# A change to a kernel

A Trainium2 kernel in raw Bass. Each change is traced through the code before it is run; then its result is given, and at the end why.

## The inputs

From the reference program:

~~~python
D_MODEL = 1024
BATCH = 1
SEQ = 256
DEPTH = 1
DEC_BATCH = 1
DEC_SEQ = 1024
PAST_LEN = 256
GRID_W = 64
ROPE_THETA = 10000.0
NORM_EPS = 1e-6
MLA_HEADS = 4
QK_NOPE = 128
QK_ROPE = 64
V_HEAD = 128
Q_LORA = 384
KV_LORA = 256
MLA_WIDTH = MLA_HEADS * V_HEAD
SSM_HEADS = 8
SSM_HEAD_DIM = 64
SSM_WIDTH = SSM_HEADS * SSM_HEAD_DIM
SSM_GROUPS = 2
D_STATE = 128
D_CONV = 3
CHUNK = 128
CONV_DIM = SSM_WIDTH + 2 * SSM_GROUPS * D_STATE
MIX_WIDTH = MLA_WIDTH + SSM_WIDTH
IN_WIDTH = Q_LORA + KV_LORA + QK_ROPE + SSM_WIDTH + CONV_DIM + 2 * SSM_HEADS
D_FF = -(-8 * D_MODEL // (3 * 256)) * 256
Q_BLOCK = 128
kernel_name = "hybrid_mla_ssd_prefix_dit_step"
_drawn_inputs = setup_inputs
def setup_inputs(seed: int = 0) -> dict:
    key = jax.random.key(seed)
    ks = iter(jax.random.split(key, 32))
    nrm = lambda shape, s=1.0: jax.random.normal(next(ks), shape, jnp.float32) * s
    gain = lambda shape: 1.0 + 0.1 * jax.random.normal(next(ks), shape, jnp.float32)
    u = jax.random.uniform(next(ks), (DEPTH, 2, SSM_HEADS), jnp.float32)
    dt0 = jnp.exp(u * (math.log(0.1) - math.log(0.001)) + math.log(0.001))
    dt_bias = dt0 + jnp.log(-jnp.expm1(-dt0))
    a_log = jnp.log(jax.random.uniform(next(ks), (DEPTH, 2, SSM_HEADS), jnp.float32, 1.0, 16.0))
    return {
        "x_prompt": nrm((BATCH, SEQ, D_MODEL)),
        "x_sample": nrm((DEC_BATCH, DEC_SEQ, D_MODEL)),
        "cache_ckv": nrm((DEC_BATCH, DEPTH, PAST_LEN, KV_LORA)),
        "cache_krope": nrm((DEC_BATCH, DEPTH, PAST_LEN, QK_ROPE)),
        "state_ssm": nrm((DEC_BATCH, DEPTH, 2, SSM_HEADS, SSM_HEAD_DIM, D_STATE), 0.1),
        "c": nrm((DEC_BATCH, D_MODEL)),
        "c_ctx": nrm((D_MODEL,)),
        "w_mod": nrm((DEPTH, D_MODEL, 6 * D_MODEL), D_MODEL ** -0.5),
        "b_mod": nrm((DEPTH, 6 * D_MODEL), 0.01),
        "g_pre_mix": gain((DEPTH, D_MODEL)),
        "g_post_mix": gain((DEPTH, D_MODEL)),
        "w_in": nrm((DEPTH, D_MODEL, IN_WIDTH), D_MODEL ** -0.5),
        "g_q": gain((DEPTH, Q_LORA)),
        "w_uq": nrm((DEPTH, Q_LORA, MLA_HEADS * (QK_NOPE + QK_ROPE)), Q_LORA ** -0.5),
        "g_kv": gain((DEPTH, KV_LORA)),
        "w_ukv": nrm((DEPTH, KV_LORA, MLA_HEADS * (QK_NOPE + V_HEAD)), KV_LORA ** -0.5),
        "conv_w": nrm((DEPTH, D_CONV, CONV_DIM), D_CONV ** -0.5),
        "conv_b": nrm((DEPTH, CONV_DIM), 0.01),
        "dt_bias": dt_bias,
        "a_log": a_log,
        "d_skip": gain((DEPTH, SSM_HEADS)),
        "g_ssm_out": gain((DEPTH, SSM_WIDTH)),
        "w_out": nrm((DEPTH, MIX_WIDTH, D_MODEL), MIX_WIDTH ** -0.5),
        "g_pre_ffn": gain((DEPTH, D_MODEL)),
        "g_post_ffn": gain((DEPTH, D_MODEL)),
        "w_gate": nrm((DEPTH, D_MODEL, D_FF), D_MODEL ** -0.5),
        "w_up": nrm((DEPTH, D_MODEL, D_FF), D_MODEL ** -0.5),
        "w_down": nrm((DEPTH, D_FF, D_MODEL), D_FF ** -0.5),
    }
def setup_inputs(seed=0):
    import zlib
    import numpy as np
    out = dict(_drawn_inputs(seed))
    spreads = {}
    factors = {'cache_ckv': 5.022,
     'cache_krope': 8.0,
     'b_mod': 3.304,
     'g_q': 8.0,
     'conv_b': 4.158,
     'd_skip': 22.349,
     'state_ssm': 53.891}
    for name, (base, spread) in spreads.items():
        noise = np.random.default_rng([zlib.crc32(name.encode()), seed]).standard_normal(out[name].shape)
        drawn = base * np.exp(spread * noise) if base else spread * noise
        out[name] = __import__('jax').numpy.asarray(drawn.astype(out[name].dtype))
    for name, factor in factors.items():
        out[name] = (out[name] * factor).astype(out[name].dtype)
    return out
~~~

## The kernel

This version passes the check below. Parts that the changes do not touch are left out, as marked.

~~~python
import itertools
from contextlib import ExitStack
import concourse.bass as bass
from concourse import mybir
P = 128
F32 = mybir.dt.float32
F32R = mybir.dt.float32r
BF16 = mybir.dt.bfloat16
ALU = mybir.AluOpType
ACT = mybir.ActivationFunctionType
AX_X = mybir.AxisListType.X
D = 1024
KD = D // P
N_LAT, N_PROMPT, N_CACHE = 1024, 256, 256
T = N_LAT + N_PROMPT
NT = T // P
NT_LAT = N_LAT // P
BLOCKS = [(0, 512), (512, 512), (1024, 256)]
EPS = 1e-6
HEADS, NOPE, ROPE, VD = 4, 128, 64, 128
# ... lines 21 to 23 left out
NKEY = T + N_CACHE
# ... lines 25 to 27 left out
FT = D_FF // P
HT, TH, TC, FH = NT // 2, T // 2, T // 4, FT // 2
# ... lines 30 to 40 left out
MOD_W = 256
# ... lines 42 to 49 left out
        self.eng, self.sem, self.n = eng, sem, 0
# ... lines 51 to 53 left out
    def wait(self, back=0):
# ... lines 55 to 60 left out
        self.nc, self.dram, self.outs, self.sems, self.old, self.home = nc, dram, outs, [], [], {}
# ... lines 62 to 70 left out
    def sem(self, name):
        self.sems.append(self.nc.alloc_semaphore(name=name))
        return self.sems[-1]
# ... lines 74 to 82 left out
def flat(ap):
    return ap.rearrange("p a b -> p (a b)")
# ... lines 85 to 89 left out
        self.L, self.xn, self.banks, self.full = L, xn, banks, full
        self.hi, self.lo, self.a, self.s = hT_hi, hT_lo, scale_col, shift_col
        self.transposed, self.modulated, self.rounded, self.h_ready = (
            L.sem(f"n1_{n}") for n in ("transposed", "modulated", "rounded", "h_ready"))
# ... lines 94 to 96 left out
        t0, w = BLOCKS[b][0] // P, BLOCKS[b][1] // P
# ... lines 98 to 124 left out
        self.xn, self.junk = xn, junk
        self.ssq, self.ms, self.rstd = (small[:, i * NT:(i + 1) * NT] for i in range(3))
# ... lines 127 to 154 left out
        self.L, self.raw, self.hi, self.lo, self.banks, self.psC, self.rows = L, raw, hi, lo, banks, psC, rows
        self.loaded = [L.sem(f"m1_w_loaded{i}") for i in range(KD)]
        self.half_loaded = L.sem("m1_half_loaded")
        self.hi_ready, self.lo_ready, self.product, self.row_ready, self.turned, self.col_ready, self.scaled = (
            L.sem(f"m1_{n}") for n in ("w_hi", "w_lo", "product", "row_ready", "turned", "col_ready", "scaled"))
    def load(self, eng, k):
        half = KD // 2 * MOD_W
# ... lines 162 to 208 left out
        both = slice(k, k + KD + 1, KD)
        L = self.L
# ... lines 211 to 219 left out
        self.L, self.first, self.last, self.banks, self.depth, self.slots = L, first, last, banks, depth, slots
# ... lines 221 to 223 left out
        self.gate = L.sb(st, f"{tag}_gate", [2, 2, MOD_W])
        self.psM = L.ps(st, f"{tag}_psM", [P, banks, 512])
        self.psC = L.ps(st, f"{tag}_psC", [P, 512])
        self.loaded = [L.sem(f"{tag}_w_loaded{i}") for i in range(depth)]
        self.row_out = [L.own_sem(f"{tag}_row_out{i}") for i in range(2)]
        self.hi_ready, self.lo_ready, self.product, self.row_ready, self.turned, self.col_ready = (
            L.sem(f"{tag}_{n}") for n in ("w_hi", "w_lo", "product", "row_ready", "turned", "col_ready"))
# ... lines 231 to 300 left out
def split3(pe, out, w_hi, w_lo, x_hi, x_lo, first, last, onto=False):
    pe.matmul(out, w_hi, x_hi, start=first, stop=False, skip_group_check=onto)
    pe.matmul(out, w_hi, x_lo, start=False, stop=False, skip_group_check=onto)
    return pe.matmul(out, w_lo, x_hi, start=False, stop=last, skip_group_check=onto)
def load_landed(L, sp, rows, c):
    chunk, b = slice(c * P, (c + 1) * P), c // 4
# ... lines 307 to 313 left out
        raw = L.sb(st, "win_raw", [P, 2, KD, P])
# ... lines 315 to 330 left out
        def at(name, home, skip, shape, dt=F32):
            return nc.alloc_sbuf_tensor_at(name, shape, dt, offset=L.home[home] + skip)
# ... lines 333 to 342 left out
        ss, ms, rs = (at(f"y_{n}", "conv_acc", 4384 + 64 * k, [P, NT]) for k, n in enumerate(("ss", "ms", "rs")))
        sf = at("sf", "cond_st", 0, [P, 2, SW])
        L.rows = in_hi
        L.table = at("rope_table", "hT_lo", 6 * T * 4, [P, T])
        L.wq_raw = at("wq_raw", "hT_lo", 7 * T * 4, [P, KQ, 256])
        L.wk_raw = at("wk_raw", "hT_lo", 7 * T * 4 + KQ * 1024, [P, KKV, P])
        L.wv_raw = at("wv_raw", "cache_in", 4096, [P, KKV, 256])
        L.early = [L.home["hT_hi"], L.home["hT_hi"] + 4 * T * 4, L.home["hT_lo"] + 6 * T * 4, L.home["hT_lo"] + 7 * T * 4,
                   L.home["hT_lo"] + 7 * T * 4 + KQ * 1024, L.home["cache_in"] + 4096]
# ... lines 352 to 362 left out
        first = FirstMod(L, lambda k: staged[:, :, k, 0:KD // 2 * MOD_W], (mod.hi[:, 0, :, :], spare_hi[:]),
                         (mod.lo[:, 0, :, :], spare_lo[:]), (mod.psM[:, 0, :], psP[:, 0, 1, :]), mod.psC, first_rows)
# ... lines 365 to 367 left out
        turn = Turn(L, L.xn, turn_bank, conv[:, 0:1024].rearrange("p (a n) -> p a n", a=2), L.hT_hi, L.hT_lo, L.scale1,
                    L.mod[:, 0:KD, :])
# ... lines 370 to 381 left out
        L.w_early, L.cache_in, L.kr_in = (L.own_sem("at_" + n) for n in ("w_early", "cache_in", "kr_in"))
        L.q_in, L.kv_in = ([L.own_sem(f"at_{n}_in{b}") for b in range(3)] for n in ("q", "kv"))
        L.mix_stored, L.fin_out = mix_stored, fin_out
# ... lines 385 to 399 left out
        da, u, up = e, lw, cq
# ... lines 401 to 404 left out
        psD, psE = mod.psC[:, MOD_W:512], mod.psM[:, 0, MOD_W:512]
# ... lines 406 to 421 left out
        after = lambda m: MODS.get(number.get(m), ())[len(midway(m)):]
# ... lines 423 to 430 left out
        chunk = lambda c: slice(c * P, (c + 1) * P)
# ... lines 432 to 438 left out
        psF = psP[:].rearrange("p a b n -> p (a b) n")
# ... lines 440 to 1259 left out
    ORDER = (0, 1, 4, 5, 6, 7, 2, 3)
# ... lines 1261 to 1263 left out
        self.L = L
        at = lambda name, skip, shape, dt=F32: L.nc.alloc_sbuf_tensor_at(name, shape, dt, offset=L.o_v + skip)
        self.first, self.second = at("wo_first", 20480, [P, 11, D], F32R), at("wo_second", 71680, [P, 5, D], F32R)
# ... lines 1267 to 1270 left out
        self.hi, self.lo, self.mixS_loaded, self.mix_hi, self.mix_lo = (
            L.own_sem("op_" + n) for n in ("w_hi", "w_lo", "s0_loaded", "m0_hi", "m0_lo"))
# ... lines 1273 to 1296 left out
def phase_attention(L):
# ... lines 1298 to 1300 left out
    with ExitStack() as st:
# ... lines 1302 to 1305 left out
        v_hi, v_lo = (L.sb(st, f"v_{n}", [P, NKEY // P, 2, VD], F32R) for n in ("hi", "lo"))
        q_hi, q_lo = (L.sb(st, f"q_{n}", [P, T], F32R) for n in ("hi", "lo"))
        qr, prob = L.qr, L.prob
        prod = L.sb(st, "q_prod", [P, T])
# ... lines 1310 to 1318 left out
        S = flat(psS[:])
# ... lines 1320 to 1594 left out
        def _(pe):
            def project(h, kind, only=None):
                for b, n, i in of_kind(h, kind):
# ... lines 1598 to 1612 left out
                    elif kind == "v":
                        for j in range(2):
                            ks = slice((c0 + j) * P, (c0 + j + 1) * P)
# ... lines 1616 to 1626 left out
            def scores(u, piece):
                t = units[u][1]
                last = piece == len(pieces(u)) - 1
# ... lines 1630 to 1633 left out
                if t == 0:
                    _, first, _ = of_kind(h, "q")[0]
# ... lines 1636 to 1642 left out
                for col, k0, w in pieces(u)[piece:piece + 1]:
                    out, ks = S[:, col:col + w], slice(k0, k0 + w)
# ... lines 1645 to 1732 left out
def phase_mix_ffn(L):
    nc = L.nc
    L.next_phase()
    R = 3
    LATE = 5
    ORDER = [j for f in range(FH) for j in (f, f + FH)]
    NP = 7
    o_v = L.o_v
    def at(name, offset, shape, dt=F32):
        return nc.alloc_sbuf_tensor_at(name, shape, dt, offset=o_v + offset)
    SLOT = TH * 4
    o_raw, o_ring = 56 * SLOT, 56 * SLOT + 8192
    assert o_v + o_ring + 12288 + 4096 <= nc.sbuf_top, (o_v, nc.sbuf_base, nc.sbuf_top)
# ... lines 1746 to 1748 left out
    y = at("op_y", 108544, [P, 2, D])
# ... lines 1750 to 1755 stand in the diff
    slots = at("gv", 0, [P, 56, TH], F32R)
    raw0 = at("raw_gu", o_raw, [P, 2, 2, 512])
    wv = at("gu_ring", o_ring, [P, R, 2, 512], F32R)
    p1_first = at("first_p1", SLOT, [P, TH])
    t1_raw = at("first_t1", 48 * SLOT, [P, 4 * TH])[:]
    s1 = L.const[:, P:P + 512]
    def v_part(r, part):
        if r == 0:
            return slots[:, 52:56, :] if part else slots[:, 0:8:2, :]
        if r == 6:
            return slots[:, 48:52, :] if part else slots[:, 1:8:2, :]
        a = 8 * r + 4 * part
        return slots[:, a:a + 4, :]
    spot = lambda h, kk: L.hraw[:, h, kk, :, :, :].rearrange("p t k c -> p (t k c)")
    quarter = lambda h, kk: spot(h, kk).rearrange("p (i n) -> p i n", i=4)
    lot, lot2, lot3 = quarter(1, 0), quarter(0, 0), quarter(0, 1)
    g1 = [lot[:, 0, :], lot[:, 1, :], lot2[:, 0, :]]
# ... lines 1773 to 1779 stand in the diff
    o_late = 8 * SLOT + 35328
    late_h = at("d_hid_late", o_late, [P, LATE, 2, TH], F32R)
    late_w = at("d_w_late", o_late + LATE * 2 * SLOT, [P, LATE, 2, 512], F32R)
    b11, b22, b21, b12 = (at(f"d_{n}", 24 * SLOT + i * 22528, [P, FH, 512])
                          for i, n in enumerate(("b11", "b22", "b21", "b12")))
    rows = at("fi_rows", 0, [P, 2, D])
# ... lines 1786 to 1792 left out
    with ExitStack() as st:
        ps = L.ps(st, "psF", [P, 8, 512])
        psY = [ps[:, 0:2, :], ps[:, 2:4, :]]
        psT = ps[:, 4:6, :].rearrange("p a (k c) -> p (a k) c", c=P)
        psJ = flat(ps[:, 6:8, :])
        psA, psC, psD = (lambda c, i=i: ps[:, 2 * i + c, 0:TC] for i in (0, 1, 3))
        x_loaded = [L.sem(f"op_x_loaded{i}") for i in range(2)]
        s_loaded = [L.sem(f"op_s_loaded{i}") for i in range(2)]
        y_stored = [L.sem(f"op_y_stored{i}") for i in range(2)]
        gate_loaded = [L.sem(f"op_g_loaded{g}") for g in range(2)]
        (sq2, ms2_r, rs2_r, xn_r, m_hi_r, m_lo_r, w_half, done, sq, ms_op, rs_op, yt, y_op, nh_set,
         gate_r, turned, modulated, mod_b, paired, v0_hi, v0_lo) = (
            L.sem("op_" + n) for n in ("y_squared", "y_ms", "y_rstd", "xn", "m_hi", "m_lo", "w_half",
# ... lines 1806 to 1811 stand in the diff
             "u3_read", "c11", "c22", "c12", "silu1", "silu2", "hid1", "hid2", "hs_made", "hs_stored"))
        hr_loaded = [L.sem(f"dn_hid_loaded{i}") for i in range(3)]
        wd_loaded = [L.sem(f"dn_w_loaded{i}") for i in range(4)]
        b12_loaded = [L.sem(f"dn_b12_loaded{i}") for i in range(FH)]
        (h_hi, h_lo, w_hi, w_lo, t1_made, t2_made, t3_made, t4_made, dprod, ev_a, ev_d, v_made, c_done) = (
            L.sem("dn_" + n) for n in ("h_hi", "h_lo", "w_hi", "w_lo", "t1_made", "t2_made", "t3_made", "t4_made",
                                       "product", "copied", "added", "v_made", "c_done"))
        y_loaded = [L.sem(f"fi_y_loaded{i}") for i in range(2)]
        stored = [L.sem(f"fi_stored{i}") for i in range(3)]
        row_loaded, row_ready, sq_a, sq_b, mean_r, ms_r, rs_r, fi_yt, y_r = (L.sem("fi_" + n) for n in (
            "row_loaded", "row_ready", "sq_a", "sq_b", "mean", "ms", "rs", "scaled", "y"))
        block = st.enter_context(nc.Block())
        NQ = NP * FT
        NE = NP * FH
        q_of = lambda n, r: NP * n + r
        whole = lambda ap: ap.rearrange("p t k c -> p (t k c)")
        tokens = lambda ap: ap.rearrange("p t k c -> p k t c")
        hblock = lambda h, kk: L.hraw[:, h, kk, :, :, :]
# ... lines 1830 to 1838 stand in the diff
            return hblock(*((0, 0), (0, 1), (1, 0), None, (0, 0), (0, 1), (1, 1))[i])
# ... lines 1840 to 1845 left out
        def x_tile(t):
            if t < NT_LAT:
                return L.dram["x_sample"][t * P:(t + 1) * P, :]
            return L.dram["x_prompt"][(t - NT_LAT) * P:(t - NT_LAT + 1) * P, :]
        def mixes(t):
# ... lines 1851 to 1857 stand in the diff
            return ps[:, g % 8, :]
        def d_block(s):
            return (b11, b21, b22, b11, b11, b12, b21)[s]
# ... lines 1861 to 1867 left out
        def _(sp):
            def load_mix(t):
                if t >= 3:
                    sp.wait_ge(m_lo_r, 2 * t - 4)
                sp.dma_start(flat(mixS[:, t % 2, :, :]), L.mixS[t]).then_inc(s_loaded[t % 2], 16)
            def load_x(t):
                if t >= 2:
                    sp.wait_ge(turned, t - 1)
                sp.dma_start(xn[:, t % 2, :], x_tile(t)).then_inc(x_loaded[t % 2], 16)
            def store_y(t):
                sp.wait_ge(y_op, t + 1)
# ... lines 1879 to 1890 stand in the diff
                    sp.wait_ge(hs_stored, 16 * 7 * m)
# ... lines 1892 to 1904 left out
            sp.dma_start(gate_b[:], L.dram["b_mod"][:, c2].to_broadcast([P, D])).then_inc(gate_loaded[0], 16)
            sp.dma_start(gate_g[:], L.dram["g_post_mix"].to_broadcast([P, D])).then_inc(gate_loaded[0], 16)
            sp.wait_ge(wo.lo, KD)
            for g in range(2):
                sp.dma_start(gate_rows[:, g, :], L.gate_rows[g:g + 1, c2].to_broadcast([P, D])
                             ).then_inc(gate_loaded[g], 16)
            for t in range(NT):
                if 1 <= t < NT - 2:
# ... lines 1913 to 1918 stand in the diff
            L.clear_old()
# ... lines 1920 to 1925 left out
            def load_d(e):
                s, f = divmod(e, FH)
                if e == 0:
                    sp.wait_ge(prod, 2 * q_of(FT - 1, 2) + 2)
# ... lines 1930 to 1953 left out
            def store_out(t):
                sp.wait_ge(y_r, t + 1)
                dst = (L.outs["sample"][0, t * P:(t + 1) * P, :] if t < NT_LAT else
# ... lines 1957 to 1984 left out
        def _(act):
            def mix_hi(t):
                if t >= 2:
                    act.wait_ge(done, t - 1)
                act.wait_ge(s_loaded[t % 2], 16 * ((t + 1) // 2))
                for i, part in enumerate(mixes(t)):
                    act.activation(mix_part(t, 0, i), part, ACT.Copy).then_inc(m_hi_r, 1)
            def modulate(t):
                act.wait_ge(turned, t + 1)
                g = int(t >= NT_LAT)
                for k in range(KD // 2 if t == NT - 1 else KD):
                    op = act.activation(L.hraw[:, t // HT, k // 4, t % HT, k % 4, :], psT[:, k, :], ACT.Identity,
                                        bias=L.mod[:, 3 * KD + k, g:g + 1], scale=L.scale2[:, k, g:g + 1])
                op.then_inc(modulated, 1)
            def v0_high(u):
# ... lines 2000 to 2026 stand in the diff
                    act.wait_ge(gate_r, 4)
                elif q >= R:
                    act.wait_ge(prod, 2 * (q - R) + 2)
                act.activation(wv[:, q % R, 0, :], block_of(r, n), ACT.Copy).then_inc(wv_hi, 1)
            def sink(n, r, c, dst, copied):
                act.wait_ge(prod, 2 * q_of(n, r) + c + 1)
# ... lines 2033 to 2047 stand in the diff
                    if r == 0:
                        sink(n, 0, c, p1_first if n == 0 else g1[n % 3], p1_read)
                    elif r == 2:
                        sink(n, 2, c, g2[n % 3], u2_read)
                    elif r == 4:
                        sink(n, 4, c, up2, u3_read)
# ... lines 2054 to 2059 left out
            def highs(e):
# ... lines 2061 to 2068 left out
                act.activation(ring_h(e, 0), hr[:, e % 3, :], ACT.Copy).then_inc(h_hi, 1)
                if s < 3:
                    act.wait_ge(wd_loaded[e % 4], 16 * (e // 4 + 1))
                else:
                    act.wait_ge((t1_made, t2_made, t3_made, t4_made)[s - 3], f + 1)
# ... lines 2074 to 2091 stand in the diff
                for u in V0_AT.get(t, ()):
# ... lines 2093 to 2108 stand in the diff
                        gate1(n)
                    if n == FT - 1 and r >= 4:
                        highs(r - 4)
            gate2(FT - 1)
            def keep(s):
                for u in range(HT):
# ... lines 2115 to 2117 left out
                    dst = {0: acc_a, 2: acc_b, 3: acc_c}[s]
# ... lines 2119 to 2154 left out
        def _(dve):
            def mix_lo(t):
                dve.wait_ge(m_hi_r, 2 * t)
                for i, part in enumerate(mixes(t)):
                    dve.tensor_tensor(mix_part(t, 1, i), part, mix_part(t, 0, i).bitcast(F32), ALU.subtract
                                      ).then_inc(m_lo_r, 1)
            def gate_terms(g):
                dve.wait_ge(gate_loaded[g], (48, 16)[g])
                dve.tensor_tensor(gate_rows[:, g, :], gate_rows[:, g, :], gate_b[:], ALU.add).then_inc(gate_r, 1)
                dve.wait_ge(gate_r, 2 * g + 1)
                dve.tensor_tensor(gate_rows[:, g, :], gate_rows[:, g, :], gate_g[:], ALU.mult).then_inc(gate_r, 1)
                dve.wait_ge(gate_r, 2 * g + 2)
            def v0_low(u):
# ... lines 2168 to 2219 stand in the diff
                    if r == 1:
                        dve.wait_ge(p1_read, 2 * n + c + 1)
                        add_c(g1[n % 3], p1_first if n == 0 else g1[n % 3], psC, c, c11)
                    elif r == 4:
                        dve.wait_ge(u3_read, 2 * n + c + 1)
                        add_c(up2, up2, psD, c, c22)
                    elif r == 5:
                        dve.wait_ge(silu1, n + 1)
                        dve.tensor_tensor(g1[n % 3][:, chunk(c)], g1[n % 3][:, chunk(c)], psA(c), ALU.mult
                                          ).then_inc(hid1, 1)
                    elif r == 6:
                        dve.wait_ge(u2_read, 2 * n + c + 1)
                        add_c(g2[n % 3], g2[n % 3], psD, c, c12)
# ... lines 2233 to 2236 left out
            def pair_sum(m, i):
                a, b = (2 * m) % 3, (2 * m + 1) % 3
                if i == 0:
                    dve.wait_ge(hid1, 4 * m + 4)
                    dve.wait_ge(hid2, 2 * m + 2)
# ... lines 2242 to 2248 stand in the diff
                    ins = dve.tensor_tensor(hs[1], hs[0], g1[a], ALU.subtract)
                elif i == 2:
                    ins = dve.tensor_tensor(hs[2], g1[a], g2[a], ALU.subtract)
                else:
                    dve.wait_ge(hs_made, 4 * m + 2)
                    ins = dve.tensor_tensor(hs[3], g1[b], hs[1], ALU.subtract)
                ins.then_inc(hs_made, 1)
            def lows(e):
                s, f = divmod(e, FH)
                dve.wait_ge(h_hi, e + 1)
                dve.tensor_tensor(ring_h(e, 1), hr[:, e % 3, :], ring_h(e, 0).bitcast(F32), ALU.subtract
                                  ).then_inc(h_lo, 1)
                dve.wait_ge(w_hi, e + 1)
                dve.tensor_tensor(ring_w(e, 1), d_block(s)[:, f, :], ring_w(e, 0).bitcast(F32), ALU.subtract
# ... lines 2263 to 2288 stand in the diff
                dve.wait_ge(rs2_r, t + 1)
                dve.wait_ge(y_op, t + 1)
                dve.tensor_scalar(xn[:, s, :], y[:, s, :], rs2[:, t:t + 1], None, ALU.mult).then_inc(xn_r, 1)
                for u in V0_AT.get(t, ()):
# ... lines 2293 to 2301 stand in the diff
                                       L.mod[:, 3 * KD + k, 1:2], ALU.mult, ALU.add)
# ... lines 2303 to 2310 stand in the diff
                        t4()
# ... lines 2312 to 2321 stand in the diff
                        lows(r - 4)
            hidden2(FT - 1)
            for i in range(4):
                pair_sum(FH - 1, i)
            def weight_sum(s, f):
                if s == 2:
                    dve.wait_ge(b12_loaded[f], 16)
                    dve.tensor_tensor(b11[:, f, :], b12[:, f, :], b11[:, f, :], ALU.subtract).then_inc(t1_made, 1)
# ... lines 2330 to 2376 left out
            def finish(t):
# ... lines 2378 to 2381 left out
                for i, x in enumerate(((acc_d, acc_a)[late], (acc_b, acc_c)[late])):
                    half = slice(512 * i, 512 * i + 512)
# ... lines 2384 to 2415 left out
        def _(pe):
            def turn(t):
                pe.wait_ge(xn_r, t + 1)
                if t >= 1:
                    pe.wait_ge(modulated, t)
                for k in range(KD):
                    mm = pe.transpose(psT[:, k, :], xn[:, t % 2, k * P:(k + 1) * P], L.ident)
                mm.then_inc(turned, 1)
            for t in range(NT):
                if t == 0:
                    pe.wait_ge(wo.mix_lo, 2)
                else:
                    pe.wait_ge(m_lo_r, 2 * t)
                if t >= 2:
                    pe.wait_ge(yt, t - 1)
                order = wo.ORDER if t == 0 else range(KD)
                for k in order:
                    if t == 0:
                        pe.wait_ge(wo.lo, order.index(k) + 1)
                    for half in range(2):
                        cols = slice(half * 512, (half + 1) * 512)
                        mm = split3(pe, psY[t % 2][:, half, :], mix[:, t % 2, 0, k, :], mix[:, t % 2, 1, k, :],
# ... lines 2438 to 2444 stand in the diff
                for r in range(NP):
                    q = q_of(n, r)
                    pe.wait_ge(wv_lo, q + 1)
                    if n == 0:
# ... lines 2449 to 2461 stand in the diff
                            pe.wait_ge(c11, 2 * (n - 1) + c + 1)
# ... lines 2463 to 2468 left out
                        elif r == 5:
# ... lines 2470 to 2484 stand in the diff
                return split3(pe, d_bank(HT * s + u), ring_h(e, 0)[:, us], ring_h(e, 1)[:, us], ring_w(e, 0),
                              ring_w(e, 1), f == 0, f == f_last)
            def bank_free(g):
                if g < 6:
                    pe.wait_ge(hid1, 2 * FT)
                elif g < 8:
                    pe.wait_ge(c12, 2 * FT)
                else:
                    s, u = divmod(g - 8, HT)
                    if s in (0, 2, 3):
                        pe.wait_ge(ev_a, {0: 0, 2: 1, 3: 2}[s] * HT + u + 1)
                    else:
                        pe.wait_ge(ev_d, {1: 0, 4: 1, 5: 2}[s] * HT + u + 1)
# ... lines 2498 to 2512 left out
def hybrid_layer_kernel(nc, dram, outs):
    with ExitStack() as stack:
        L = Layer(nc, dram, outs)
        sb = L.sb
        L.const = sb(stack, "const", [P, N_CONST])
        L.ident = L.const[:, K_ID:K_ID + P]
        L.fold = L.const[:, K_FOLD:K_FOLD + P]
        L.cols = sb(stack, "cols", [P, N_COLS])
        L.mod = sb(stack, "mod", [P, 6 * KD, 2])
        L.scale1, L.scale2 = (sb(stack, f"scale{i}", [P, KD, 2]) for i in (1, 2))
        L.y1 = nc.dram_tensor("y1_scratch", (NT, P, D), F32, kind="Internal").ap()
        L.mixS = nc.dram_tensor("ssm_mix_scratch", (NT, P, SW), F32, kind="Internal").ap()
        L.u_s = nc.dram_tensor("u_scratch", (2, 16, T), F32, kind="Internal").ap()
        L.q_s = nc.dram_tensor("q_scratch", (KQ, P, T), F32, kind="Internal").ap()
        L.kv_s = nc.dram_tensor("kv_scratch", (KKV, P, NKEY), F32, kind="Internal").ap()
        L.kr_s = nc.dram_tensor("kr_scratch", (P, NKEY), F32, kind="Internal").ap()
        L.hv = nc.dram_tensor("hid_variants", (7, FH, P, TH), F32, kind="Internal").ap()
        L.gate_rows = nc.dram_tensor("gate_rows", (2, 6 * D), F32, kind="Internal").ap()
# ... lines 2531 to 2588 left out
    for half, where in enumerate((pos // 64, pos % 64)):
# ... lines 2590 to 2595 left out
def kernel(**inputs):
# ... lines 2597 to 2643 left out
        "w_gate": f_tiles(a["w_gate"][0]), "w_up": f_tiles(a["w_up"][0]), "w_down": a["w_down"][0].reshape(FT, P, D),
# ... lines 2645 to 2647 left out
    arrays, dram = {}, {}
    for name, v in dram_arrays.items():
        arrays[f"in_{name}"] = np.ascontiguousarray(v)
        dram[name] = nc.dram_tensor(f"in_{name}", v.shape, F32, kind="ExternalInput").ap()
    outs = {n: nc.dram_tensor(f"out_{n}", shape, F32, kind="ExternalOutput").ap() for n, shape in _OUTS}
# ... lines 2653 to 2655 left out
~~~

## The check

Each version is built for the chip and then run in the instruction-level simulator with its race detector on. The run must end, and the outputs must be finite and agree with the reference within bounds. A version can fail by a data race, a semaphore race, a deadlock, NaN or inf, wrong values, a read of memory that it has not written, or a refusal by the build. The simulator fills memory that was never written with NaN and refuses most reads of bytes that still belong to an earlier tile. The race detector takes semaphore waits and drains, with what follows from them, as order. Queue order serves between TensorE's matmuls and transposes, except in the row-tile case below; on another engine it does not order a compute instruction's write after an earlier compute instruction's read, whatever the distance. It also counts as data races, when nothing orders them, two engines on one PSUM bank and 32-partition quadrant, reads included; two matmuls from different row tiles of one tiling mode into one bank and quadrant; and two Pool instructions in which different Q7 cores both read or both write the same 16 partitions, the cores being counted from each operand's start partition. A wait on an engine's compute instruction covers its earlier compute instructions. Most reads of SBUF or PSUM bytes last written under another tensor's name are refused, padding included.

## Change 1, to the kernel above

~~~diff
--- before.py
+++ after.py
@@ -1750,6 +1750,7 @@
     xn = at("op_xn", 116736, [P, 2, D])
     gate_rows = at("op_rows", 124928, [P, 2, D])
     gate_b, gate_g = (at(f"op_{n}", o_raw + 16384 + i * 4096, [P, D]) for i, n in enumerate("bg"))
+    gate_odd = at("raw_gate_odd", o_ring + 12288, [P, 2, 512])
     smalls = L.cols[:, 0:6 * NT].rearrange("p (i t) -> p i t", i=6)
     ss, ms, rs, ss2, ms2, rs2 = (smalls[:, i, :] for i in range(6))
     nh = L.cols[:, 6 * NT:6 * NT + 1]
@@ -1773,7 +1774,7 @@
     g2 = [lot[:, 2, :], lot2[:, 1, :], lot2[:, 2, :]]
     up2 = lot[:, 3, :]
     hs = [lot3[:, i, :] for i in range(4)]
-    raws = [raw0, spot(1, 1)[:, 0:2 * D].rearrange("p (a b n) -> p a b n", a=2, b=2)]
+    raws = [(raw0[:, 0, :, :], raw0[:, 1, :, :]), (gate_odd[:], spot(1, 1)[:, 0:D].rearrange("p (b n) -> p b n", b=2))]
     hr = at("d_hid", 8 * SLOT, [P, 3, TH])
     hh = at("d_hid_ring", 8 * SLOT + 7680, [P, 3, 2, TH], F32R)
     wr = at("d_w_ring", 8 * SLOT + 23040, [P, 3, 2, 512], F32R)
@@ -1806,6 +1807,7 @@
                                        "product", "squared", "ms", "rstd", "scaled", "y", "nh_set", "gate",
                                        "turned", "modulated", "mod_b", "paired", "v0_hi", "v0_lo"))
         w_loaded = [L.sem(f"gu_w_loaded{i}") for i in range(2)]
+        gate_early = L.sem("gu_gate_early")
         (v_hi, v_lo, t_made, s_made, wv_hi, wv_lo, prod, p1_read, u2_read, u3_read, c11, c22, c12, silu1,
          silu2, hid1, hid2, hs_made, hs_stored) = (L.sem("gu_" + n) for n in (
              "v_hi", "v_lo", "t_made", "s_made", "wv_hi", "wv_lo", "product", "p1_read", "u2_read",
@@ -1830,9 +1832,10 @@
         chunk = lambda c: slice(c * TC, (c + 1) * TC)
         v_view = lambda i, part: v_part(i, part).rearrange("p k (t c) -> p k t c", c=P)
         def block_of(r, n):
-            raw = raws[n % 2]
-            return (raw[:, 0, 0, :], raw[:, 0, 1, :], raw[:, 0, 0, :], s1, raw[:, 1, 0, :], raw[:, 1, 1, :],
-                    raw[:, 0, 1, :])[r]
+            gate, up = raws[n % 2]
+            return (gate[:, 0, :], gate[:, 1, :], gate[:, 0, :], s1, up[:, 0, :], up[:, 1, :], gate[:, 1, :])[r]
+        def w_count(n):
+            return 32 * (n // 2 + 1) - 16 * (n % 2)
         def v_source(i):
             if i == 3:
                 return t1_raw.rearrange("p (t k c) -> p t k c", t=HT, k=4)
@@ -1851,7 +1854,17 @@
             return L.mixA[:, :, t * P:(t + 1) * P], mixS[:, t % 2, :, :]
         def mix_part(t, part, i):
             return mix[:, t % 2, part, 4 * i:4 * i + 4, :]
-        V0_AT = {5: (0,), 6: (1, 2), 7: (3,), 8: (4,)}
+        V0_AT = {3: (0, 1), 4: (2,), 5: (3,), 6: (4,)}
+        V_CUT = 3
+        def v_count(i, half=1):
+            return 1 if i == 1 else 2 * i - 2 + half
+        def v_half(i, half, ap):
+            if i == 1:
+                return ap
+            if i == 2:
+                return ap[:, :, (0, V_CUT)[half]:(V_CUT, HT)[half], :]
+            return ap[:, 2 * half:2 * half + 2, :, :]
+        k_half = lambda ap, half: ap[:, :, 2 * half:2 * half + 2, :]
         def v0_tile(u, part):
             return v_part(0, part)[:, :, u * P:(u + 1) * P]
         def d_bank(g):
@@ -1879,12 +1892,12 @@
                 sp.dma_start(L.y1[t], y[:, t % 2, :]).then_inc(y_stored[t % 2], 16)
             def load_w(n):
                 if n == 1:
-                    sp.wait_ge(v_lo, 7)
+                    sp.wait_ge(v_lo, v_count(6))
                 if n >= 2:
                     sp.wait_ge(wv_lo, q_of(n - 2, 6) + 1)
                 for i, w in enumerate(("w_gate", "w_up")):
-                    sp.dma_start(raws[n % 2][:, i, :, :].rearrange("p a n -> p (a n)"), L.dram[w][ORDER[n]]
-                                 ).then_inc(w_loaded[n % 2], 16)
+                    if (n, i) != (1, 0):
+                        sp.dma_start(flat(raws[n % 2][i]), L.dram[w][ORDER[n]]).then_inc(w_loaded[n % 2], 16)
             def store_pair(m):
                 n = 2 * m + 1
                 if m >= 1:
@@ -1913,6 +1926,9 @@
                     load_mix(t + 2)
                 if t == 1:
                     load_w(0)
+                if t == 4:
+                    sp.wait_ge(gate_r, 4)
+                    sp.dma_start(flat(raws[1][0]), L.dram["w_gate"][ORDER[1]]).then_inc(gate_early, 16)
                 store_y(t)
                 if t + 2 < NT:
                     load_x(t + 2)
@@ -2000,27 +2016,32 @@
                 act.wait_ge(m_lo_r, 2 * HT - 2)
                 act.wait_ge(modulated, u + 1)
                 act.activation(v0_tile(u, 0), L.hraw[:, 0, 0, u, :, :], ACT.Copy).then_inc(v0_hi, 1)
-            def v_high(i, t0=0, t1=HT):
+            def v_high(i, half=1):
                 if i == 1:
                     act.wait_ge(w_half, 1)
                     act.wait_ge(modulated, HT)
                 elif i == 2:
                     act.wait_ge(done, NT)
-                    act.wait_ge(paired, 3 * t1)
-                elif i in (3, 5):
-                    act.wait_ge(t_made, (i - 1) // 2)
-                if i == 5:
+                    act.wait_ge(paired, (3 * V_CUT, 3 * HT - 1)[half])
+                elif i == 3:
+                    act.wait_ge(t_made, half + 1)
+                elif i == 4:
+                    act.wait_ge(paired, 3 * HT)
+                elif i == 5:
+                    act.wait_ge(t_made, 3)
                     for s in range(2):
                         act.wait_ge(y_stored[s], 16 * (NT // 2))
-                if i == 6:
+                elif i == 6:
                     act.wait_ge(c11, 2)
-                    act.wait_ge(v_lo, 4)
-                act.activation(v_view(i, 0)[:, :, t0:t1, :], tokens(v_source(i))[:, :, t0:t1, :], ACT.Copy
+                    act.wait_ge(v_lo, v_count(3))
+                act.activation(v_half(i, half, v_view(i, 0)), v_half(i, half, tokens(v_source(i))), ACT.Copy
                                ).then_inc(v_hi, 1)
             def w_high(q):
                 n, r = divmod(q, NP)
-                if r in (0, 1, 5):
-                    act.wait_ge(w_loaded[n % 2], 32 * (n // 2 + 1))
+                if n == 1 and r in (0, 1):
+                    act.wait_ge(gate_early, 16)
+                elif r in (0, 1, 5):
+                    act.wait_ge(w_loaded[n % 2], w_count(n))
                 else:
                     act.wait_ge(s_made, 4 * n + {3: 1, 4: 2, 2: 3, 6: 4}[r])
                 if q == 2:
@@ -2033,15 +2054,15 @@
                 act.activation(dst[:, chunk(c)], psA(c), ACT.Copy).then_inc(copied, 1)
             def evict(n, r):
                 if r == 0 and n == 1:
-                    act.wait_ge(t_made, 2)
-                    act.wait_ge(v_lo, 3)
+                    act.wait_ge(t_made, 3)
+                    act.wait_ge(v_lo, v_count(2))
                 if r == 0 and n == 2:
-                    act.wait_ge(v_lo, 5)
+                    act.wait_ge(v_lo, v_count(4))
                 if r == 0 and n >= 3:
                     act.wait_ge(hs_stored, 16 * 7 * ((n - 3) // 2 + 1))
                 if r == 2 and n == 0:
-                    act.wait_ge(t_made, 2)
-                    act.wait_ge(v_lo, 3)
+                    act.wait_ge(t_made, 3)
+                    act.wait_ge(v_lo, v_count(2))
                 if r == 4 and n >= 1:
                     act.wait_ge(hid2, n)
                 for c in range(2):
@@ -2074,18 +2095,20 @@
                 act.activation(ring_w(e, 0), d_block(s)[:, f, :], ACT.Copy).then_inc(w_hi, 1)
             for n in range(wo.AHEAD, KD):
                 wo.act_hi(act, n)
+            mix_hi(1)
             for t in range(NT):
-                if t + 1 < NT:
-                    mix_hi(t + 1)
-                else:
+                if t == NT - 1:
                     v_high(1)
+                if t >= 1:
                     modulate(t - 1)
                 act.wait_ge(done, t + 1)
                 if t >= 1:
                     act.wait_ge(sq2, t)
                 act.activation(psJ, flat(psY[t % 2]), ACT.Square, accum_out=ss[:, t:t + 1]).then_inc(sq, 1)
-                if 1 <= t < NT - 1:
-                    modulate(t - 1)
+                if t + 2 < NT:
+                    mix_hi(t + 2)
+                elif t == NT - 1:
+                    v_high(2, 0)
                 act.wait_ge(y_op, t + 1)
                 act.wait_ge(sq, t + 1)
                 act.activation(psJ, y[:, t % 2, :], ACT.Square, accum_out=ss2[:, t:t + 1]).then_inc(sq2, 1)
@@ -2093,16 +2116,21 @@
                     v0_high(u)
                 if 5 <= t <= 7:
                     w_high(t - 5)
-            v_high(2, 0, HT - 1)
+            evict(0, 0)
+            w_high(R)
             modulate(NT - 1)
-            v_high(2, HT - 1, HT)
+            v_high(2, 1)
+            v_high(3, 0)
+            v_high(3, 1)
             for n in range(FT):
                 for r in range(NP):
-                    evict(n, r)
-                    if n == 0 and r < 4:
-                        v_high(r + 3)
-                    if q_of(n, r) + R < NQ:
-                        w_high(q_of(n, r) + R)
+                    if (n, r) != (0, 0):
+                        evict(n, r)
+                        if q_of(n, r) + R < NQ:
+                            w_high(q_of(n, r) + R)
+                    if n == 0 and 1 <= r < 4:
+                        for half in range(2):
+                            v_high(r + 3, half)
                     if r == 0 and n >= 1:
                         gate2(n - 1)
                     if r == (4 if n == 0 else 2):
@@ -2168,52 +2196,56 @@
                 dve.wait_ge(v0_hi, u + 1)
                 dve.tensor_tensor(v0_tile(u, 1), L.hraw[:, 0, 0, u, :, :], v0_tile(u, 0).bitcast(F32), ALU.subtract
                                   ).then_inc(v0_lo, 1)
-            def pair(u):
-                dve.wait_ge(modulated, u + HT + 1)
+            def pair(u, first=0, last=3):
                 b12, b22, b11 = (flat(L.hraw[:, h, kk, u, :, :]) for h, kk in ((1, 0), (1, 1), (0, 0)))
-                dve.tensor_tensor(b12, b22, b12, ALU.subtract).then_inc(paired, 1)
-                dve.wait_ge(paired, 3 * u + 1)
-                dve.tensor_tensor(b12, b12, b11, ALU.add).then_inc(paired, 1)
-                dve.wait_ge(paired, 3 * u + 2)
-                dve.wait_ge(v0_lo, u + 1)
-                dve.tensor_tensor(b11, b12, b11, ALU.subtract).then_inc(paired, 1)
-            def v_low(i, t0=0, t1=HT):
-                dve.wait_ge(v_hi, i if i < 2 else i + (t1 == HT))
-                dve.tensor_tensor(v_view(i, 1)[:, :, t0:t1, :], tokens(v_source(i))[:, :, t0:t1, :],
-                                  v_view(i, 0)[:, :, t0:t1, :].bitcast(F32), ALU.subtract).then_inc(v_lo, 1)
-            def t1():
-                dve.wait_ge(yt, NT)
-                dve.wait_ge(paired, 3 * HT)
-                dve.tensor_tensor(t1_raw, whole(hblock(1, 1)), whole(hblock(1, 0)), ALU.subtract).then_inc(t_made, 1)
+                if first == 0:
+                    dve.wait_ge(modulated, u + HT + 1)
+                    dve.tensor_tensor(b12, b22, b12, ALU.subtract).then_inc(paired, 1)
+                    dve.wait_ge(paired, 3 * u + 1)
+                    dve.tensor_tensor(b12, b12, b11, ALU.add).then_inc(paired, 1)
+                if last == 3:
+                    dve.wait_ge(paired, 3 * u + 2)
+                    dve.wait_ge(v0_lo, u + 1)
+                    dve.tensor_tensor(b11, b12, b11, ALU.subtract).then_inc(paired, 1)
+            def v_low(i, half=1):
+                dve.wait_ge(v_hi, v_count(i, half))
+                dve.tensor_tensor(v_half(i, half, v_view(i, 1)), v_half(i, half, tokens(v_source(i))),
+                                  v_half(i, half, v_view(i, 0)).bitcast(F32), ALU.subtract).then_inc(v_lo, 1)
+            def t1(half):
+                if half == 0:
+                    dve.wait_ge(yt, NT)
+                    dve.wait_ge(paired, 3 * HT)
+                dve.tensor_tensor(k_half(t1_raw.rearrange("p (t k c) -> p t k c", t=HT, k=4), half),
+                                  k_half(hblock(1, 1), half), k_half(hblock(1, 0), half), ALU.subtract
+                                  ).then_inc(t_made, 1)
             def t4():
                 dve.wait_ge(v_lo, 1)
                 dve.tensor_tensor(whole(hblock(0, 1)), whole(hblock(0, 1)), whole(hblock(1, 0)), ALU.subtract
                                   ).then_inc(t_made, 1)
             def w_low(q):
                 n, r = divmod(q, NP)
-                raw = raws[n % 2]
+                gate, up = raws[n % 2]
                 dve.wait_ge(wv_hi, q + 1)
                 dve.tensor_tensor(wv[:, q % R, 1, :], block_of(r, n), wv[:, q % R, 0, :].bitcast(F32), ALU.subtract
                                   ).then_inc(wv_lo, 1)
                 if r == 0:
                     if n >= 1:
                         dve.wait_ge(wv_lo, q_of(n - 1, 6) + 1)
-                    dve.tensor_tensor(s1, raw[:, 1, 0, :], raw[:, 1, 1, :], ALU.add).then_inc(s_made, 1)
+                    dve.wait_ge(w_loaded[n % 2], w_count(n))
+                    dve.tensor_tensor(s1, up[:, 0, :], up[:, 1, :], ALU.add).then_inc(s_made, 1)
                     dve.wait_ge(s_made, 4 * n + 1)
-                    dve.tensor_tensor(raw[:, 1, 0, :], raw[:, 0, 0, :], raw[:, 1, 0, :], ALU.subtract
-                                      ).then_inc(s_made, 1)
+                    dve.tensor_tensor(up[:, 0, :], gate[:, 0, :], up[:, 0, :], ALU.subtract).then_inc(s_made, 1)
                 elif r == 1:
                     dve.wait_ge(s_made, 4 * n + 2)
                     dve.wait_ge(wv_lo, q + 1)
-                    dve.tensor_tensor(raw[:, 0, 0, :], s1, raw[:, 0, 0, :], ALU.subtract).then_inc(s_made, 1)
+                    dve.tensor_tensor(gate[:, 0, :], s1, gate[:, 0, :], ALU.subtract).then_inc(s_made, 1)
                     dve.wait_ge(s_made, 4 * n + 3)
-                    dve.tensor_tensor(raw[:, 0, 1, :], raw[:, 0, 1, :], raw[:, 0, 0, :], ALU.subtract
-                                      ).then_inc(s_made, 1)
+                    dve.tensor_tensor(gate[:, 1, :], gate[:, 1, :], gate[:, 0, :], ALU.subtract).then_inc(s_made, 1)
             def add_c(dst, src, bank, c, added):
                 dve.tensor_tensor(dst[:, chunk(c)], src[:, chunk(c)], bank(c), ALU.add).then_inc(added, 1)
             def evict(n, r):
                 if n == 0 and r == 1:
-                    dve.wait_ge(t_made, 2)
+                    dve.wait_ge(t_made, 3)
                 for c in range(2):
                     if r in (1, 5, 6):
                         dve.wait_ge(prod, 2 * q_of(n, r) + c + 1)
@@ -2242,7 +2274,7 @@
                     if m >= 1:
                         dve.wait_ge(hs_stored, 16 * 7 * m)
                     else:
-                        dve.wait_ge(v_lo, 6)
+                        dve.wait_ge(v_lo, v_count(5))
                     ins = dve.tensor_tensor(hs[0], g2[a], g2[b], ALU.add)
                 elif i == 1:
                     dve.wait_ge(hs_made, 4 * m + 1)
@@ -2263,26 +2295,26 @@
                                   ).then_inc(w_lo, 1)
             for n in range(wo.AHEAD, KD):
                 wo.dve_lo(dve, n)
+            mix_lo(1)
             for t in range(NT):
-                if t + 1 < NT:
-                    mix_lo(t + 1)
-                else:
-                    v_low(1)
-                    pair(HT - 2)
                 if t in (0, 3):
                     gate_terms(t // 3)
                 s, g = t % 2, int(t >= NT_LAT)
                 dve.wait_ge(sq, t + 1)
                 dve.tensor_scalar(ms[:, t:t + 1], ss[:, t:t + 1], 1.0 / D, EPS, ALU.mult, ALU.add).then_inc(ms_op, 1)
-                dve.wait_ge(rs_op, t + 1)
                 if t >= 2:
                     dve.wait_ge(y_stored[s], 16 * (t // 2))
                     dve.wait_ge(xn_r, t - 1)
-                dve.scalar_tensor_tensor(y[:, s, :], flat(psY[s]), rs[:, t:t + 1], gate_rows[:, g, :],
-                                         ALU.mult, ALU.mult).then_inc(yt, 1)
+                dve.tensor_tensor(y[:, s, :], flat(psY[s]), gate_rows[:, g, :], ALU.mult).then_inc(yt, 1)
+                dve.wait_ge(rs_op, t + 1)
                 dve.wait_ge(yt, t + 1)
                 dve.wait_ge(x_loaded[s], 16 * (t // 2 + 1))
-                dve.tensor_tensor(y[:, s, :], y[:, s, :], xn[:, s, :], ALU.add).then_inc(y_op, 1)
+                dve.scalar_tensor_tensor(y[:, s, :], y[:, s, :], rs[:, t:t + 1], xn[:, s, :], ALU.mult, ALU.add
+                                         ).then_inc(y_op, 1)
+                if t + 2 < NT:
+                    mix_lo(t + 2)
+                else:
+                    pair(t - HT - 1, 0, 2)
                 dve.wait_ge(sq2, t + 1)
                 dve.tensor_scalar(ms2[:, t:t + 1], ss2[:, t:t + 1], 1.0 / D, EPS, ALU.mult, ALU.add
                                   ).then_inc(ms2_r, 1)
@@ -2293,9 +2325,13 @@
                     v0_low(u)
                 if 5 <= t <= 7:
                     w_low(t - 5)
-                if 6 <= t < NT - 1:
+                if 6 <= t < NT - 2:
                     pair(t - HT - 1)
-            v_low(2, 0, HT - 1)
+                if t + 2 >= NT:
+                    pair(t - HT - 1, 2)
+                if t == NT - 2:
+                    v_low(1)
+            v_low(2, 0)
             dve.wait_ge(turned, NT)
             for k in range(KD // 2, KD):
                 op = dve.tensor_scalar(L.hraw[:, 1, 1, HT - 1, k - 4, :], psT[:, k, :], L.scale2[:, k, 1:2],
@@ -2303,8 +2339,12 @@
             op.then_inc(mod_b, 1)
             dve.wait_ge(mod_b, 1)
             pair(HT - 1)
-            v_low(2, HT - 1, HT)
-            t1()
+            v_low(2, 1)
+            t1(0)
+            w_low(R)
+            t1(1)
+            v_low(3, 0)
+            v_low(3, 1)
             for n in range(FT):
                 for r in range(NP):
                     if n == 0 and r == 1:
@@ -2312,10 +2352,11 @@
                     if r == 0 and n >= 1:
                         hidden2(n - 1)
                     evict(n, r)
-                    if n == 0 and r < 4:
-                        v_low(r + 3)
-                    if q_of(n, r) + R < NQ:
+                    if (n, r) != (0, 0) and q_of(n, r) + R < NQ:
                         w_low(q_of(n, r) + R)
+                    if n == 0 and 1 <= r < 4:
+                        for half in range(2):
+                            v_low(r + 3, half)
                     if n >= 2 and n % 2 == 0 and 1 <= r <= 4:
                         pair_sum(n // 2 - 1, r - 1)
                     if n == FT - 1 and r >= 4:
@@ -2438,7 +2479,7 @@
                                     wo.part(k, 0)[:, cols], wo.part(k, 1)[:, cols], k == 0, k == order[-1])
                     if t == NT - 1 and k == 3:
                         mm.then_inc(w_half, 1)
-                    if t >= 1 and k == 6:
+                    if t >= 1 and k == (6 if t < NT - 1 else 5):
                         turn(t - 1)
                 mm.then_inc(done, 1)
             for n in range(FT):
@@ -2449,13 +2490,21 @@
                         if r == 0:
                             pe.wait_ge(v0_lo, HT)
                             pe.wait_ge(yt, NT - 1)
-                        else:
-                            pe.wait_ge(v_lo, 1 if r == 1 else r + 1)
-                        if r == 1:
+                        elif r == 1:
+                            pe.wait_ge(v_lo, v_count(1))
                             pe.wait_ge(yt, NT)
-                        if r == 3:
+                        elif r == 2:
+                            pe.wait_ge(v_lo, v_count(2))
+                        elif r == 3:
                             pe.wait_ge(sq2, NT)
-                    for c in range(2):
+                    dst = (psA, psC, psA, psD, psA, psA, psD)[r]
+                    def product(c, k):
+                        ks = slice(k * P, (k + 1) * P)
+                        mm = split3(pe, dst(c), wv[:, q % R, 0, ks], wv[:, q % R, 1, ks], v_part(r, 0)[:, k, chunk(c)],
+                                    v_part(r, 1)[:, k, chunk(c)], r in (0, 1, 3) and k == 0, k == 3, r in (2, 4, 5, 6))
+                        if k == 3:
+                            mm.then_inc(prod, 1)
+                    def bank_free(c):
                         if r == 0 and n >= 1:
                             pe.wait_ge(hid1, 2 * (n - 1) + c + 1)
                         elif r == 1 and n >= 1:
@@ -2470,15 +2519,21 @@
                             pe.wait_ge(u3_read, 2 * n + c + 1)
                         elif r == 6:
                             pe.wait_ge(c22, 2 * n + c + 1)
-                        dst = (psA, psC, psA, psD, psA, psA, psD)[r](c)
+                    if n == 0 and r >= 3:
+                        for c in range(2):
+                            bank_free(c)
+                        for half in range(2):
+                            pe.wait_ge(v_lo, v_count(r, half))
+                            for k in (2 * half, 2 * half + 1):
+                                for c in range(2):
+                                    product(c, k)
+                        continue
+                    for c in range(2):
+                        bank_free(c)
                         for k in range(4):
-                            ks = slice(k * P, (k + 1) * P)
-                            mm = split3(pe, dst, wv[:, q % R, 0, ks], wv[:, q % R, 1, ks],
-                                        v_part(r, 0)[:, k, chunk(c)], v_part(r, 1)[:, k, chunk(c)],
-                                        r in (0, 1, 3) and k == 0, k == 3, r in (2, 4, 5, 6))
-                        mm.then_inc(prod, 1)
-                    if n == 0 and r == 1:
-                        turn(NT - 1)
+                            product(c, k)
+                        if n == 0 and r == 1 and c == 0:
+                            turn(NT - 1)
             def down(e, u, f_last):
                 s, f = divmod(e, FH)
                 us = slice(u * P, (u + 1) * P)
~~~

### Trace

1. Hunks in order.
 - New `gate_odd` at `o_ring + 12288`, 4096 B. `raws` becomes (gate, up) pairs, with the odd up half in `spot(1, 1)`.
 - New semaphore `gate_early`; `w_count`, `block_of`.
 - `V0_AT` moves earlier; `v_count`, `v_half`, `k_half` are added.
 - SP: `load_w` skips (1, 0), and the early gate load goes out at t = 4.
 - ACT: `v_high` in halves, new waits, the t loop reordered, `evict(0, 0)`, `w_high(R)` and V3 moved before the n loop.
 - DVE: `pair` split, `t1` in halves (`t_made` now reaches 3), `yt`/`y_op` regrouped, the t loop and n loop reordered.
 - PE: `turn` at k = 5 for t = 9; `product`/`bank_free`; c interleaved for n = 0, r >= 3; `turn(NT - 1)` inside r = 1.

2. `gate_odd`: does it fit, and whose bytes are these? `wv` is 3·2·512·4 = 12288 B, so it ends where `gate_odd` starts. The existing assert already includes `+ 12288 + 4096`. `gate_g` sits at `o_raw + 16384 + 4096` = `o_ring + 12288`, the same bytes. The load waits `gate_r >= 4`; DVE's two `gate_terms` give 2 each, and the fourth is the last read of `gate_g`. DVE issues it at t = 3, needing only x and mix tiles that SP loaded before its t = 4. No cycle. `b12` ends at 24·2560 + 4·22528 = 151552 = `o_ring`, so it does not reach here.

3. Weight counts. For n = 1 only the up DMA increments `w_loaded[1]`: 16 = `w_count(1)`. For n = 3 the total is 48 = 32·2 − 16. Even n keep 32, 64. ACT waits `gate_early` 16 for n = 1, r = 0 and 1. DVE at r = 0 now waits `w_loaded` before reading `up`. Refill n = 3 waits `wv_lo` of (1, 6), the last use of the gate pair. The up load for n = 1 waits `v_lo >= v_count(6)` = 11, after `spot(1, 1)` has been read as V6.

4. V counts. `v_low` runs 1; (2,0), (2,1); (3,0), (3,1); and so on to (6,1): 1, 2, 3, 4, 5, 6, 7, 8, 9, 10, 11, equal to `2 * i - 2 + half`. ACT issues `v_high` in the same order. `hs` waits 9 (V5), `g1[2]` waits 7 (V4), V6's high part waits 5 (`t1_raw` free) and `c11` 2 (`p1_first` free). All match the sources.

5. T loop, deadlock? ACT: `mix_hi(1)`, then `mix_hi(t + 2)` after `done` t+1, which is exactly its own wait. DVE: `mix_lo(t + 2)` after `y_op`. PE at t needs `m_lo_r` 2t, from DVE trip t−2. `turn(t - 1)` needs `xn_r` t, from DVE trip t−1, which waits on `mix_hi(t + 1)`, behind only `done` t. `modulate(t - 1)` needs `turned` t, given by PE inside trip t before `done` t+1. SP's `load_mix(k + 2)` waits `m_lo_r` 2k, from DVE trip k−2. The chain advances.

6. V0 earlier: at t = 3, `v0_high(0)` and `(1)` wait `m_lo_r >= 8`, i.e. `mix_lo(4)`, issued at DVE t = 2; `modulated` is 3 by then. At t = 6, u = 4 needs 5 and has 6. The low half goes to slots 52–55, bytes 133120–143360, after `gate_rows` ends at 124928 + 8192 = 133120. Where `mixA` lies is left out; the printed waits are the same as before, only reached sooner.

7. `yt` regrouped: `flat(psY[s])` is the only PSUM input. DVE waited `sq` t+1, behind ACT's `done`, so the bank is final and ACT's read is over. The in-place `scalar_tensor_tensor` waits `rs_op`, `yt`, `x_loaded`. `y`'s older readers are closed by `y_stored` and `xn_r` t−1. `psY` is released by `yt`, now raised by its only DVE reader.

8. `pair`. u = 0, 1 at t = 6, 7 give 6. At t = 8, `pair(2, 0, 2)` waits 7 between its ops and reaches 8; `pair(2, 2)` waits 8 and `v0_lo` 3, reaching 9. At t = 9 the count goes to 11, then 12. Finally u = 4 gives 13, 14, 15. `v_high(2, 0)` waits 9, three whole tiles; `(2, 1)` waits 14, when tile 4's `b12` is final. DVE concurrently writes only other tiles u.

9. Does `v_low(1)` at DVE t = 8 hang? It needs `v_high(1)` at ACT t = 9, waiting `w_half` from PE t = 9, k = 3. PE gets there with `m_lo_r` 18 (DVE t = 7) and `yt` 8 (t = 7). `pair(2, 2)` precedes it, so `v_high(2, 0)` also gets its 9.

10. Tail. ACT `evict(0, 0)` waits `prod` 1, 2. PE had waited `m_lo_r` 18 first, so tile 9 of the mix has been read before `p1_first` is written. `w_high(3)` needs `s_made` 1 (DVE t = 5) and `prod` 2. `modulate(9)` needs `turned` 10: PE r = 1, c = 0 with `v_lo` 1, `yt` 10, `xn_r` 10, `modulated` 9. PSUM: psA in banks 0–1, psC 2–3, psT 4–5, psD 6–7, so `turn` overlaps none being read, and ACT reads psT's bank 4 while DVE reads 5.

11. `t1` writes slots 48–51 over the end of `xn` and over `gate_rows`. `yt` NT covers the gate rows; `turned` NT, earlier on DVE, covers PE's read of `xn` and, through `xn_r`, DVE's own. V3 halves wait `t_made` 1 and 2; `t4` makes 3, and the three `t_made` waits moved from 2 to 3. DVE's `add_c` into `lot` waits that 3, which covers its earlier reads of block (1, 0); ACT's reads of it were covered by `v_hi` 3.

12. n = 0 order. DVE r = 1: `t4`, `prod` 4, `w_low(4)` on `wv_hi` 5 (ACT needs `prod` 4), then V4. r = 2: ACT `evict(0, 2)` needs `prod` 6; PE r = 2 needs `v_lo` 3 and `wv_lo` 3. r = 3: PE needs `v_lo` 4, 5, `wv_lo` 4, `sq2` 10; none waits on V6. r = 6 needs 10, 11, given by DVE at r = 3. No loop.

13. PE interleave: c = 0 and c = 1 use different banks, so the start at r = 3, k = 0 clears only its own. `prod` still rises c = 0 then c = 1 at k = 3. Some `bank_free` branches are left out. The later `def bank_free(g)` rebinds the name only after the n loop, and each call in the loop uses the one just defined.

14. The riskiest new access is the early gate DMA over `gate_g`, closed by `sp.wait_ge(gate_r, 4)`; next is the halved `t1`, closed by `yt`, `turned` and `paired` 15. Every printed count agrees and no cycle or unordered pair was found. The forecast is a pass, with doubt left for the unprinted layout lines.

Verdict before the run: it passes the check (chance of passing: 83 in 100).

### Result

The version passed the check. It also gave the right result on a Trainium2 chip.

## Why change 1 passed

A near version failed with a data race:

~~~text
PsumBankConflict: PSUM bank conflict (core 0): DVE READ(psF) and the earlier Activation READ(psF) both use PSUM bank 0, partitions 0-31, and nothing orders them: the earlier instruction is Activation instruction #442 and engine DVE is only synchronized with Activation instructions through #441.
Prior Instruction I-9013 : ACT Activation wait:S[op_product]>=1 out=[dt.float32@psF_set+3072:[[4096, 128], [1, 1024]], dt.float32@cols_set:[[141, 128], [1, 1]]] in=[dt.float32@psF_set:[[4096, 128], [1, 1024]], 0, 1, 0] func=ActivationFunctionType.Square  update:S[op_squared]++1
[cut]
~~~

From that version to this one (the hunks that bear on the fault; 3 others are left out):

~~~diff
--- before.py
+++ after.py
@@ -2301,13 +2301,10 @@
                     gate_terms(t // 3)
                 s, g = t % 2, int(t >= NT_LAT)
-                dve.wait_ge(done, t + 1)
+                dve.wait_ge(sq, t + 1)
+                dve.tensor_scalar(ms[:, t:t + 1], ss[:, t:t + 1], 1.0 / D, EPS, ALU.mult, ALU.add).then_inc(ms_op, 1)
                 if t >= 2:
                     dve.wait_ge(y_stored[s], 16 * (t // 2))
                     dve.wait_ge(xn_r, t - 1)
                 dve.tensor_tensor(y[:, s, :], flat(psY[s]), gate_rows[:, g, :], ALU.mult).then_inc(yt, 1)
-                dve.wait_ge(sq, t + 1)
-                dve.tensor_scalar(ms[:, t:t + 1], ss[:, t:t + 1], 1.0 / D, EPS, ALU.mult, ALU.add).then_inc(ms_op, 1)
-                if t + 2 >= NT:
-                    pair(t - HT - 1, 0, 1)
                 dve.wait_ge(rs_op, t + 1)
                 dve.wait_ge(yt, t + 1)
@@ -2471,5 +2470,4 @@
                 if t >= 2:
                     pe.wait_ge(yt, t - 1)
-                    pe.wait_ge(sq, t - 1)
                 order = wo.ORDER if t == 0 else range(KD)
                 for k in order:
@@ -2493,9 +2491,7 @@
                             pe.wait_ge(v0_lo, HT)
                             pe.wait_ge(yt, NT - 1)
-                            pe.wait_ge(sq, NT - 1)
                         elif r == 1:
                             pe.wait_ge(v_lo, v_count(1))
                             pe.wait_ge(yt, NT)
-                            pe.wait_ge(sq, NT)
                         elif r == 2:
                             pe.wait_ge(v_lo, v_count(2))
~~~

The change takes the `rs` scalar out of DVE's read of `psY`, so that read no longer waits for `rs_op`. By its data alone it could then start as soon as `done` shows the matmuls are finished. ACT starts its own read of the same banks at that moment: `act.activation(psJ, flat(psY[t % 2]), ACT.Square, ...)` also waits `done` t+1 and, from t = 1, only its own `sq2` t besides.

What keeps them apart is `dve.wait_ge(sq, t + 1)`, placed before `dve.tensor_tensor(y[:, s, :], flat(psY[s]), gate_rows[:, g, :], ALU.mult)`. The kernel before the change had that wait too, and `rs_op` besides.

The near version waited `done` there and took `sq` only after the multiply. Its message names the ACT Square I-9013, waiting `op_product` >= 1 (the t = 0 trip), and a DVE read in bank 0. The DVE instruction is cut; in the printed code that multiply is DVE's only read of bank 0 before it waits `sq` 1, which would order it after I-9013.

The rule is in the check, the message and the Trainium skill's PSUM page: two engines on one bank and quadrant conflict, reads included. Because `yt` now follows `sq` on DVE, the near version's PE waits on `sq` could go.

The trace in hindsight. The forecast was right. Step 7 decided it: "DVE waited `sq` t+1, behind ACT's `done`" is the line whose loss gave the near version's message.

Step 8 is false in "DVE concurrently writes only other tiles u". Past `paired` 14, the third op of `pair(HT - 1)` writes `b11` of tile 4, the tile that `v_high(2, 1)` reads; it is safe because `b11` is block (0, 0) and V2 reads (1, 0).

Step 11 is false in "the three `t_made` waits moved from 2 to 3". Four moved: two in ACT's `evict`, one in DVE's, and `v_high(5)`, formerly `(i - 1) // 2` = 2.

Two uses of "only" are too strong, without harm. In step 2 DVE also needs `gate_loaded[1]` and `y_stored[0]`, which SP starts before its t = 4. In step 5 `mix_hi(t + 1)` also stands behind `s_loaded` and, on ACT, `sq2` t−1.

Steps 6 and 13 noted left-out lines; step 10's mix claim also leans on the unprinted `mixA` layout. The pass settles those for the simulator.

To carry over. When a fused op that reads PSUM is split so that it no longer needs a scalar derived from another engine's read of the same bank, check that it still waits on that engine's semaphore and not just on the matmul's, since two reads conflict as well.
